# A change to a kernel

A Trainium2 kernel in Tile for eight cores. Each change is traced through the code before it is run; then its result is given, and at the end why.

## The inputs

From the reference program:

~~~python
D_MODEL = 2048
BATCH = 1
SEQ = 256
DEPTH = 2
POOL_WIDTH = D_MODEL // 2
POOL_WINDOWS = (2, 4, 8, 16)
POOL_GROUP = POOL_WIDTH // len(POOL_WINDOWS)
HEAD_DIM = 128
N_HEADS = (D_MODEL - POOL_WIDTH) // HEAD_DIM
N_KV = 2
GROUP_SIZE = N_HEADS // N_KV
ATT_WIDTH = N_HEADS * HEAD_DIM
KV_WIDTH = N_KV * HEAD_DIM
CMP_LEN = 32
CMP_STRIDE = 16
SLC_LEN = 64
SLC_TOPK = 16
WIN = 512
Q_BLOCK = 128
SLC_Q_CHUNK = 32
D_FF = -(-8 * D_MODEL // (3 * 256)) * 256
IN_COLS = POOL_WIDTH + ATT_WIDTH + 6 * KV_WIDTH + 3 * N_HEADS
NORM_EPS = 1e-6
NEG_INF = -1e30
FORCE_BONUS = 1e3
kernel_name = "hymba_pool_nsa_alibi_adaln_block"
_drawn_inputs = setup_float32
def setup_float32(seed: int = 0) -> dict:
    key = jax.random.key(0)
    ks = jax.random.split(key, 17)
    f32 = jnp.float32
    nrm = lambda k, shape, s: jax.random.normal(k, shape, f32) * s
    L = DEPTH
    return {
        "x": nrm(ks[0], (BATCH, SEQ, D_MODEL), 1.0),
        "c": nrm(ks[1], (BATCH, D_MODEL), 1.0),
        "w_ada": nrm(ks[2], (L, D_MODEL, 6 * D_MODEL), 0.5 * D_MODEL ** -0.5),
        "b_ada": nrm(ks[3], (L, 6 * D_MODEL), 0.02),
        "norm_g": 1.0 + nrm(ks[4], (L, 2, D_MODEL), 0.05),
        "w_in": nrm(ks[5], (L, D_MODEL, IN_COLS), D_MODEL ** -0.5),
        "q_gain": 1.0 + nrm(ks[6], (L, HEAD_DIM), 0.05),
        "k_gain": 1.0 + nrm(ks[7], (L, 3, HEAD_DIM), 0.05),
        "pe_cmp": nrm(ks[8], (L, 2, CMP_LEN, HEAD_DIM), 0.5),
        "w_cmp1": nrm(ks[9], (L, 2, CMP_LEN * HEAD_DIM, HEAD_DIM), (CMP_LEN * HEAD_DIM) ** -0.5),
        "w_cmp2": nrm(ks[10], (L, 2, HEAD_DIM, HEAD_DIM), HEAD_DIM ** -0.5),
        "w_pool": nrm(ks[11], (L, len(POOL_WINDOWS), POOL_GROUP, POOL_GROUP), POOL_GROUP ** -0.5),
        "pool_scale": 1.0 + nrm(ks[12], (L, POOL_WIDTH), 0.05),
        "w_out": nrm(ks[13], (L, D_MODEL, D_MODEL), D_MODEL ** -0.5),
        "w_gate_up": nrm(ks[14], (L, D_MODEL, 2 * D_FF), D_MODEL ** -0.5),
        "w_down": nrm(ks[15], (L, D_FF, D_MODEL), D_FF ** -0.5),
    }
def setup_float32(seed=0):
    import zlib
    import numpy as np
    out = dict(_drawn_inputs(seed))
    spreads = {}
    factors = {'q_gain': 8.0, 'k_gain': 8.0, 'pool_scale': 4.175}
    for name, (base, spread) in spreads.items():
        noise = np.random.default_rng([zlib.crc32(name.encode()), seed]).standard_normal(out[name].shape)
        drawn = base * np.exp(spread * noise) if base else spread * noise
        out[name] = __import__('jax').numpy.asarray(drawn.astype(out[name].dtype))
    for name, factor in factors.items():
        out[name] = (out[name] * factor).astype(out[name].dtype)
    return out
def setup_inputs():
    return {k: jnp.asarray(v).astype(jnp.bfloat16) for k, v in setup_float32(0).items()}
~~~

## The kernel

This version passes the check below. Parts that the changes do not touch are left out, as marked.

~~~python
import numpy as np
import ml_dtypes
import concourse.bass as bass
from concourse import mybir
ALL = ("core_a", "core_b", "hbm")
AF = mybir.ActivationFunctionType
OP = mybir.AluOpType
AX = mybir.AxisListType
BF = mybir.dt.bfloat16
F32 = mybir.dt.float32
GROUPS = [list(range(8))]
T, D, L = 256, 2048, 2
FF = 704
EPS = 1e-6
NEG = -1e30
BLOCKS = [[0], [1]]
WINDOW_BYTES = 850_000
ORDER = """
O:r0A0,r0B0,kvA0,kvB0,rcA0,rcB0,r1A0,r1B0,yrA0 00 01 mA- mB- i0 w6 kA0 kB0 kA0 kB0 kA0 kA0 kB0 pe qA0 qA0 kB0 kA0 w7
kA0 qA0 qB0 p0 kA0 uA0 kA0 kB0 kB0 aA0 uA0 02 qA0 qB0 kB0 uA0 aA0 aA0 qB0 uA0 uB0 uB0 kB0 uB0 aA0 aA0 aA0 uA0 uA0 aA0
aA0 qB0 aB0 uB0 aB0 aB0 w1 uB0 aB0 04 aB0 aB0 uB0 oA0 aB0 aB0 w2 oA0 oA0 oA0 03 oB0 i1 nA0 oB0 oB0 oB0 nB0 rA0 gA0 gA0
rB0 gB0 gB0 gA0 gA0 hA0 gA0 gA0 hA0 gA0 gA0 hA0 gA0 gA0 hA0 gA0 gB0 gB0 gB0 gB0 gA0 gB0 dA0 dA0 dA0 dA0 dA0 10 gB0 dA0
dA0 dA0 gB0 dA0 gB0 gB0 05 w2 11 gB0 sA0 O:r0A1,yrB0,kvA1,r0B1,rcA1,kvB1,r1A1,rdB1,r1B1 dB0 dB0 dB0 mA0 dB0 dB0 dB0
dB0 dB0 p1 dB0 kA1 qA1 kA1 kA1 kA1 sB0 mB0 kA1 kA1 qA1 kA1 kA1 uA1 uA1 qA1 uA1 uA1 12 kB1 aA1 qA1 kB1 kB1 qB1 aA1 aA1
kB1 aA1 13 uA1 kB1 kB1 qB1 aA1 aA1 kB1 uB1 kB1 uA1 qB1 aA1 aA1 uB1 qB1 uB1 uB1 aB1 14 uB1 aB1 aB1 aB1 oA1 oA1 oA1 oA1
aB1 nA1 uB1 w6 aB1 aB1 aB1 rA1 gA1 w2 gA1 gA1 w5 oB1 oB1 oB1 oB1 gA1 nB1 hA1 gA1 gA1 hA1 gA1 gA1
O:yrB1,y0A1,y1A1,frB1,f0A1,f1A1 rB1 hA1 gA1 gA1 gB1 gB1 gB1 gB1 gB1 hA1 gA1 gB1 gB1 gB1 gA1 gB1 gB1 LD dA1 gB1 gB1 dA1
dA1 dA1 dB1 dB1 dB1 dB1 dB1 dB1 dA1 dB1 dB1 dA1 dA1 dA1 dA1 dB1 15 dA1 sA1 sB1 fA1 fB1 sA1 fA1 w5
"""
LOADS = """
ada00 ada01 mn0 hg0 c10 q0 c20 u0 pl0 ada02 o0 ada03 ada04 gu00 gu2560 d0 ada05 ada10 ada11 mn1 hg1 c11 q1 c21
u1 pl1 ada12 o1 ada13 ada14 gu01 gu2561 ada15
"""
def input_shard_spec():
    return {
        "x": (None, None, ALL),
        "norm_g": (None, None, ALL),
        "w_out": (None, None, ALL),
        "w_down": (None, ALL, None),
        "w_pool": (None, ("core_a", "core_b"), None, "hbm"),
        "pool_scale": (None, ALL),
        "w_cmp1": (None, "core_b", None, None),
        "pe_cmp": (None, "core_b", None, None),
    }
def _tables():
    t = np.arange(T)
    alibi = np.zeros((8, 128, 2, 272), np.float32)
    end = np.arange(15) * 16 + 31
    for h in range(8):
        s = 2.0 ** -(h + 1)
        b = np.where(t[:, None] >= t[None, :], -s * (t[:, None] - t[None, :]), NEG)
        e = np.where(t[:, None] >= end[None, :], -s * (t[:, None] - end[None, :]), NEG)
        full = np.concatenate([b, e, np.zeros((T, 1))], 1)
        alibi[h] = full.reshape(2, 128, 272).transpose(1, 0, 2)
    pool = np.zeros((4, 128, 3, 128), np.float32)
    for gi, w in enumerate((2, 4, 8, 16)):
        lo = np.maximum(t + 1 - w, 0)
        cnt = (t + 1 - lo).astype(np.float32)
        a = ((t[:, None] >= lo[None, :]) & (t[:, None] <= t[None, :])) / cnt[None, :]
        a = a - np.eye(T)
        pool[gi, :, 0] = a[:128, :128]
        pool[gi, :, 1] = a[:128, 128:]
        pool[gi, :, 2] = a[128:, 128:]
    cols = np.zeros((8, 128, 16), np.float32)
    for c in range(8):
        r = c % 4
        isk = r in (0, 2)
        cols[c, :, 0] = -0.5 if isk else 0.0
        cols[c, :, 1] = 1.0 if r == 0 else 0.0
        cols[c, :, 2] = 1.0 if r == 2 else 0.0
        cols[c, :, 3] = 0.0 if isk else 1.0
        cols[c, :, 4] = (np.arange(128) >= 31).astype(np.float32)
        cols[c, :, 5] = 1.0
        cols[c, :, 6] = -0.5
        cols[c, :, 7] = -0.5
        for i in range(3):
            cols[c, 64 + i, 8 + i] = 1.0
    return alibi.astype(ml_dtypes.bfloat16), pool.astype(ml_dtypes.bfloat16), cols
def kernel(tc, ins, outs):
    nc = tc.nc
    out = outs[0]
    alibi_np, pool_np, cols_np = _tables()
    alibi_d = nc.inline_tensor(alibi_np, name="alibi_tab")
    pool_d = nc.inline_tensor(pool_np, name="pool_tab")
    cols_d = nc.inline_tensor(cols_np, name="cols_tab")
    ident_d = nc.inline_tensor(np.eye(128, dtype=np.float32), name="ident_tab")
    identb_d = nc.inline_tensor(np.eye(128, dtype=ml_dtypes.bfloat16), name="identb_tab")
    SYNC = mybir.DependencyInfo(mybir.DependencyClass.Sync, mybir.DependencyReason.DATA)
    stream = []
    def wdma(out_ap, in_ap, cost=1.0):
        d = nc.sync.dma_start(out=out_ap, in_=in_ap)
        n = 2 * cost
        for e in out_ap.shape:
            n *= e
        after = 0
        for prev, pn in reversed(stream):
            if after + n > WINDOW_BYTES:
                tc.add_manual_dep(d.ins, prev.ins.name, SYNC, reason="weight stream window")
                break
            after += pn
        stream.append((d, n))
        return d
    pid = nc.sync.partition_id()
    rr = pid % 4
    gg = pid // 4
    cst = tc.sbuf_pool(name="cst", bufs=1)
    wp = tc.sbuf_pool(name="wp", bufs=1)
    ap_ = tc.sbuf_pool(name="act", bufs=1)
    ps_acc = tc.psum_pool(name="ps_acc", bufs=4)
    ps_sm = tc.psum_pool(name="ps_sm", bufs=4)
    with cst as cst, wp as wp, ap_ as act, ps_acc as ps_acc, ps_sm as ps_sm:
        def acc(shape, dt=F32):
            return ps_acc.tile(shape, dt, name="acc", tag="acc")
        def small(shape, dt=F32):
            return ps_sm.tile(shape, dt, name="smps", tag="smps")
        vr = cst.tile([58, 128], BF, name="vr")
        cols = cst.tile([128, 16], F32, name="cols")
        xa = cst.tile([128, 2, 256], BF, name="xa")
        identb = cst.tile([128, 128], BF, name="identb")
        ident = cst.tile([128, 128], F32, name="ident")
        nc.scalar.dma_start(out=vr[0:16, :], in_=ins["c"].rearrange("o (k p) -> (o k) p", p=128))
        nc.scalar.dma_start(out=identb[:], in_=identb_d[:, :])
        nc.scalar.dma_start(out=xa[:], in_=ins["x"][0].rearrange("(t p) f -> p t f", p=128))
        nc.scalar.dma_start(out=ident[:], in_=ident_d[:, :])
        nc.scalar.dma_start(out=vr[40:48, :], in_=ins["norm_g"].rearrange("l i (f p) -> (l i f) p", p=128))
        nc.scalar.dma_start(out=vr[48:50, :], in_=ins["q_gain"][:, :])
        nc.scalar.dma_start(out=vr[50:56, :], in_=ins["k_gain"].rearrange("l i p -> (l i) p"))
        nc.scalar.dma_start(out=vr[56:58, :], in_=ins["pool_scale"][:, :])
        def pid_loads():
            for l in range(L):
                nc.sync.dma_start(
                    out=vr[16 + 12 * l : 28 + 12 * l, :],
                    in_=ins["b_ada"][l : l + 1, :].rearrange("o (j c e) -> (o j) c e", j=6, c=8)[:, bass.ds(pid, 1), :].rearrange(
                        "j c (f p) -> j (c f) p", p=128
                    ),
                )
            nc.sync.dma_start(out=cols[:], in_=cols_d[bass.ds(pid, 1)].rearrange("o p n -> p (o n)"))
        zb = cst.tile([32, 128], BF, name="zb")
        nc.gpsimd.memset(zb[:], 0.0)
        ones = cst.tile([128, 1], BF, name="ones")
        nc.vector.memset(ones[:], 1.0)
        W = [dict() for _ in range(L)]
        def load_ada(l, j):
            t = wp.tile([128, 16, 256], BF, name=f"ada{j}", tag=f"ada{j % 3}")
            src = ins["w_ada"][l, :, bass.ds(pid * 256 + j * 2048, 256)].rearrange("(k p) n -> p k n", p=128)
            for k0, k1 in ((0, 6), (6, 11), (11, 16)):
                wdma(t[:, k0:k1], src[:, k0:k1])
            W[l]["ada", j] = t
        def col(l, o, n):
            return ins["w_in"][l][:, bass.ds(o, n)].rearrange("(k p) n -> p k n", p=128)
        def load_hg(l):
            hg = wp.tile([128, 16, 67], BF, name="w_hg")
            wdma(hg[:, :, 0:64], col(l, (rr // 2) * 256 + gg * 128 + (rr % 2) * 64 + 2048, 64), 2.0)
            wdma(hg[:, :, 64:67], col(l, pid * 3 + 3584, 3), 2.0)
            W[l]["hg"] = hg
        def load_mn(l):
            mn = wp.tile([128, 16, 128], BF, name="w_mn")
            for h in (0, 4, 8, 12):
                wdma(mn[:, h : h + 4], col(l, rr * 256 + gg * 128 + 2560, 128)[:, h : h + 4], 2.0)
            W[l]["mn"] = mn
        def load_c1(l):
            c1 = wp.tile([128, 8, 2, 128], BF, name="w_c1")
            c1s = ins["w_cmp1"][l, 0].rearrange("(x s h p e) n -> s h p x (e n)", x=8, s=4, h=2, p=32)
            for s in range(4):
                wdma(
                    c1[32 * s : 32 * s + 32].rearrange("p x e n -> p x (e n)"),
                    c1s[s][bass.ds(rr % 2, 1)].rearrange("h p x m -> p (h x) m"),
                )
            W[l]["c1"] = c1
        def load_q(l):
            wq = wp.tile([128, 16, 128], BF, name="w_q")
            for h in (0, 4, 8, 12):
                wdma(wq[:, h : h + 4], col(l, pid * 128 + 1024, 128)[:, h : h + 4], 2.0)
            W[l]["q"] = wq
        def load_c2(l):
            c2 = wp.tile([128, 2, 128], BF, name="w_c2")
            wdma(c2[:], ins["w_cmp2"][l].rearrange("i p n -> p i n"))
            if l == 0:
                wdma(alibi[:], alibi_d[bass.ds(pid, 1)].rearrange("o p t n -> p (o t) n"))
                wdma(ptab[:], pool_d[bass.ds(pid // 2, 1)].rearrange("o p t n -> p (o t) n"))
            W[l]["c2"] = c2
        def load_u(l):
            wu = wp.tile([128, 16, 256], BF, name="w_u")
            for h, e in ((0, 5), (5, 10), (10, 16)):
                wdma(wu[:, h:e], col(l, (pid // 2) * 256, 256)[:, h:e])
            W[l]["u"] = wu
        def load_pl(l):
            wpl = wp.tile([128, 2, 128], BF, name="w_pl")
            wdma(wpl[:], ins["w_pool"][l, 0].rearrange("(k p) n -> p k n", p=128))
            W[l]["pl"] = wpl
        def load_out(l):
            wo = wp.tile([128, 16, 256], BF, name="w_o")
            src = ins["w_out"][l].rearrange("(k p) n -> p k n", p=128)
            for h, e in ((0, 5), (5, 10), (10, 16)):
                wdma(wo[:, h:e], src[:, h:e])
            W[l]["o"] = wo
        def load_gu(l, c0):
            cn, cw = (256, 256) if c0 == 0 else (448, 512)
            for h in range(2):
                t = wp.tile([128, 8, 2, cw], BF, name=f"w_gu{c0}_{h}")
                for k in range(0, 8, 2):
                    kk = h * 8 + k
                    s = ins["w_gate_up"][l, kk * 128 : (kk + 2) * 128, :].rearrange("(k p) (s c n) -> p k s c n", p=128, s=2, c=8)
                    for q in range(2):
                        wdma(t[:, k : k + 2, q, 0:cn], s[:, :, q, bass.ds(pid, 1), c0 : c0 + cn].rearrange("p k c n -> p k (c n)"))
                W[l].setdefault("gu", {})[c0, h] = t
        def load_down(l):
            ts = []
            wdma(last[0:64, :], ins["w_down"][l, 640:704, :])
            for q in range(4):
                t = wp.tile([128, 5, 512], BF, name=f"w_d{q}")
                src = ins["w_down"][l, 0:640, q * 512 : q * 512 + 512].rearrange("(k p) n -> p k n", p=128)
                wdma(t[:, 0:3], src[:, 0:3])
                wdma(t[:, 3:5], src[:, 3:5])
                ts.append(t)
            W[l]["d"] = (ts, last)
        last = cst.tile([128, 2048], BF, name="w_dl")
        nc.gpsimd.memset(last[64:128, :], 0.0)
        AT = []
        for b, blk in enumerate(BLOCKS):
            AT.append(cst.tile([128, 6, 128 * len(blk)], BF, name=f"A{b}"))
            nc.gpsimd.memset(AT[b][64:128, 5, :], 0.0)
        pe_raw = cst.tile([64, 64], BF, name="pe_raw")
        alibi = cst.tile([128, 2, 272], BF, name="alibi")
        ptab = cst.tile([128, 3, 128], BF, name="ptab")
# ... lines 226 to 241 left out
        vc = cst.tile([128, 58], F32, name="vc")
        nc.vector.tensor_copy(vc[:], vps[:])
        th = cst.tile([128, 16], F32, name="cth")
        nc.scalar.activation(th[:], vc[:, 0:16], AF.Tanh, scale=0.5)
        cs = cst.tile([128, 16], F32, name="cs")
        nc.vector.scalar_tensor_tensor(out=cs[:], in0=th[:], scalar=1.0, in1=vc[:, 0:16], op0=OP.add, op1=OP.mult)
        cond = cst.tile([128, 16], BF, name="cond")
        nc.vector.tensor_scalar(out=cond[:], in0=cs[:], scalar1=0.5, scalar2=None, op0=OP.mult)
        qg = cst.tile([128, 2], F32, name="qg")
        nc.vector.tensor_scalar(out=qg[:], in0=vc[:, 48:50], scalar1=128.0**-0.5, scalar2=None, op0=OP.mult)
        mg = cst.tile([128, 2], F32, name="mg")
# ... lines 253 to 258 left out
        peT = cst.tile([128, 2, 8, 2], BF, name="peT")
        perm = cst.tile([64, 2, 32], BF, name="perm")
# ... lines 261 to 265 left out
        X = []
        for b, blk in enumerate(BLOCKS):
            n = 128 * len(blk)
            xt = act.tile([128, 2, n], F32, name=f"x{b}_0")
            nc.vector.tensor_copy(xt[:], xps[:, :, blk[0] * 128 : blk[0] * 128 + n])
            X.append(xt)
        MOD = [dict() for _ in range(L)]
        def ada(l, j):
# ... lines 274 to 278 left out
            m = cst.tile([128, 2], F32, name=f"mod{l}_{j}")
# ... lines 280 to 287 left out
        SHAPE = dict(
# ... lines 289 to 300 left out
        BLK = {}
        def open_block(*keys):
            close_block()
            dst = []
            for nm, b in keys:
# ... lines 306 to 308 left out
                dst.append(pool.tile([64 if nm[0] == "f" and nm != "fr" else 128, 8, w(128)], BF, name=f"{nm}_{b}", tag=tag))
# ... lines 310 to 314 left out
        def close_block():
            ctx = BLK.pop("ctx", None)
            if ctx is not None:
                ctx.__exit__(None, None, None)
        def gather(key, src):
            dst, sem = BLK.pop(key)
            cc = BLK["cc"]
            inc = cc.remote_dma_broadcast_einops(
                dst[:].bitcast(mybir.dt.uint16), src.bitcast(mybir.dt.uint16), remote_sem=sem, repeat="R p f -> S p R f")
            cc.wait_inc(sem, inc, acquire=[dst[:]])
            return dst
        def alltoall(key, src):
            dst, sem = BLK.pop(key)
            cc = BLK["cc"]
            inc = cc.remote_dma_broadcast_einops(dst[:], src, remote_sem=sem, rearrange="R p S f -> S p R f")
            cc.wait_inc(sem, inc, acquire=[dst[:]])
            return dst
        def rsq(p, m, scale, expo, nm):
            n = p.shape[0]
            t = act.tile([n, m], F32, name=f"{nm}_ms")
            nc.vector.tensor_scalar(out=t[:], in0=p, scalar1=scale, scalar2=EPS, op0=OP.mult, op1=OP.add)
            o = act.tile([n, m], F32, name=f"{nm}_rs")
            nc.gpsimd.tensor_tensor(out=o[:], in0=t[:], in1=expo, op=OP.pow)
            return o
        def bcast(r, blk_n, nm, psum=None):
            p = small([128, 128 * blk_n])
            for i in range(blk_n):
                nc.tensor.matmul(p[:, i * 128 : i * 128 + 128], lhsT=r[:, i : i + 1].to_broadcast([128, 128]), rhs=ident[:], start=True, stop=True)
            return p
        def norm_begin(l, b, which):
            n = 128 * len(BLOCKS[b])
            w = 2 * (n + 1)
            snd = act.tile([128, w + 2 * len(BLOCKS[b])], BF, name=f"snd{b}")
            sq = act.tile([128, 2, n], BF, name=f"xsq{b}")
            gp = MOD[l][1 if which == 0 else 4]
            sv = snd[:, 0:w].rearrange("p (f n) -> p f n", f=2)
            return l, b, which, gp, snd, sv, sq
        def norm_part(st, ft):
            l, b, which, gp, snd, sv, sq = st
            n = 128 * len(BLOCKS[b])
            nc.scalar.activation(sq[:, ft, :], X[b][:, ft, :], AF.Square)
            nc.vector.tensor_scalar(out=sv[:, ft, 0:n], in0=X[b][:, ft, :], scalar1=gp[:, ft : ft + 1], scalar2=None, op0=OP.mult)
        def norm_finish(st):
            l, b, which, gp, snd, sv, sq = st
            nb = len(BLOCKS[b])
            w = 2 * (128 * nb + 1)
            p = small([128, nb])
            for i in range(nb):
                for ft in range(2):
                    nc.tensor.matmul(p[:, i : i + 1], lhsT=sq[:, ft, i * 128 : i * 128 + 128], rhs=ones[:], start=ft == 0, stop=ft == 1)
            sh = MOD[l][0 if which == 0 else 3]
            nc.vector.tensor_copy(sv[:, :, 128 * nb : 128 * nb + 1], sh[:].rearrange("p (f o) -> p f o", o=1))
            nc.vector.tensor_copy(snd[:, w : w + 2 * nb].bitcast(F32), p[:])
            R[b] = gather((f"r{which}", b), snd[:])
        def norm_all(l, b, which):
            st = norm_begin(l, b, which)
            for ft in range(2):
                norm_part(st, ft)
            norm_finish(st)
        def rstd(b, which):
# ... lines 375 to 378 left out
            ss = act.tile([128, nb], F32, name=f"ss{b}")
# ... lines 380 to 383 left out
            bc = act.tile([128, n], F32, name=f"rbc{which}_{b}", tag=f"rbc_{b}")
            nc.scalar.copy(bc[:], bp[:])
            BC[b] = bc
        def ktile(rcv, k, n):
            r, ft = k // 2, k % 2
            return rcv[:, r, ft * (n + 1) : ft * (n + 1) + n + 1]
        def proj_mm(b, lhs, m, half=None, p=None):
            n = 128 * len(BLOCKS[b])
            w = n + 1 if b == 0 else n
            if p is None:
                p = acc([128, n + 1])
            for k in range(16) if half is None else range(8 * half, 8 * half + 8):
                nc.tensor.matmul(p[0:m, 0:w], lhsT=lhs(k), rhs=ktile(R[b], k, n)[:, 0:w], start=k == 0, stop=k == 15)
            return p
        def proj_ev(l, b, p, m, nm):
            n = 128 * len(BLOCKS[b])
            if b == 0:
                bias = act.tile([128, 1], F32, name=f"{nm}_b")
                nc.vector.tensor_copy(bias[0:m], p[0:m, n : n + 1])
                KV[l]["bias", nm] = bias
            bias = KV[l]["bias", nm]
            t = act.tile([128, n], F32, name=f"{nm}_t{b}", tag={"u0": f"hg_t{b}", "u1": f"mn_t{b}", "q": f"gs{b}_0"}.get(nm, f"{nm}_t{b}"))
            nc.vector.tensor_tensor(out=t[0:m], in0=p[0:m, 0:n], in1=BC[b][0:m, :], op=OP.mult)
            return t, bias
        def headnorm(t, bias, b, gain, expo, dst, nm):
            nb = len(BLOCKS[b])
            n = 128 * nb
            sq = act.tile([128, n], BF, name=f"{nm}_sq{b}")
# ... lines 412 to 422 left out
        def pe_prep():
            peps = small([32, 2, 64], BF)
            for e in range(2):
                nc.tensor.transpose(peps[:, e, :], pe_raw[:, e:64:2], identb[0:64, 0:64])
            for s in range(4):
                nc.vector.tensor_copy(
                    peT[32 * s : 32 * s + 32].rearrange("p l x e -> p (l x) e"), peps[:].rearrange("p e (x s) -> p s x e", s=4)[:, s]
                )
        def pe_bias(l):
            p = small([128, 1])
            for i in range(16):
                nc.tensor.matmul(p[:], lhsT=W[l]["c1"][:, i // 2, i % 2, :], rhs=peT[:, l, i // 2, i % 2 : i % 2 + 1], start=i == 0, stop=i == 15)
            t = act.tile([128, 1], F32, name="hidpe")
            nc.vector.tensor_copy(t[:], p[:])
            KV[l]["hidpe"] = t
        KV = [dict() for _ in range(L)]
        R, BC = {}, {}
        def dims(b):
            n = 128 * len(BLOCKS[b])
            if len(BLOCKS) == 1:
                return n, 0, 15
            return (n, 0, 7) if b == 0 else (n, 7, 15)
        def kv_stage(l, b):
# ... lines 446 to 451 left out
            snd = act.tile([128, kvw], BF, name=f"kvs{b}")
# ... lines 453 to 482 left out
            kch = act.tile([128, 2, wn], BF, name=f"kch{b}")
            nc.scalar.copy(kch[:], kps[:])
            gr = act.tile([128, n], F32, name=f"gr{b}")
# ... lines 486 to 507 left out
            gt = act.tile([128, nb, 3], F32, name=f"gt{b}")
            nc.scalar.activation(gt[:], gp[:], AF.Tanh, scale=0.5)
            gates = act.tile([128, nb, 3], F32, name=f"gates{b}")
# ... lines 511 to 514 left out
        def q_stage(l, b):
            nb = len(BLOCKS[b])
            n = 128 * nb
            s2 = act.tile([128, 2 * n], BF, name=f"s2_{b}")
# ... lines 519 to 524 left out
            qT = act.tile([128, n], BF, name=f"qT{b}")
# ... lines 526 to 533 left out
        def u_stage(l, b):
# ... lines 535 to 541 left out
            uT = act.tile([128, 2, n], BF, name=f"uT{b}")
            tu, bu = proj_ev(l, b, pu0, 128, "u0")
            nc.scalar.activation(uT[:, 0, :], tu[:], AF.Identity, bias=bu[:])
            yield
            w1 = lambda k: W[l]["u"][:, k, 128 : 256]
            pu1 = proj_mm(b, w1, 128, 0)
            yield
            proj_mm(b, w1, 128, 1, pu1)
            tu, bu = proj_ev(l, b, pu1, 128, "u1")
            nc.scalar.activation(uT[:, 1, :], tu[:], AF.Identity, bias=bu[:])
# ... lines 552 to 556 left out
            z = act.tile([128, nb, 128], BF, name=f"z{b}")
            nc.scalar.copy(z[:], zp[:])
            KV[l]["z", b] = z
            yield
            pp = small([128, n])
            for i, tt in enumerate(BLOCKS[b]):
                o = pp[:, i * 128 : i * 128 + 128]
                zt = zfind(l, tt)
                if tt == 0:
                    nc.tensor.matmul(o, lhsT=zt, rhs=ptab[:, 0, :], start=True, stop=True)
                else:
                    nc.tensor.matmul(o, lhsT=zfind(l, 0), rhs=ptab[:, 1, :], start=True, stop=False)
                    nc.tensor.matmul(o, lhsT=zt, rhs=ptab[:, 2, :], start=False, stop=True)
            nc.vector.tensor_scalar(out=s2[:, 0:n], in0=pp[:], scalar1=vc[:, 56 + l : 57 + l], scalar2=None, op0=OP.mult)
        def zfind(l, tt):
            for b, blk in enumerate(BLOCKS):
                if tt in blk:
                    return KV[l]["z", b][:, blk.index(tt), :]
        def kfind(l, kt):
            for b, blk in enumerate(BLOCKS):
                if kt in blk:
                    return KV[l]["kv", b], KV[l]["v", b], blk.index(kt)
        def attend(l, b):
            n, jl, jh = dims(b)
            nj = jh - jl
            nb = n // 128
            s2, gates, qT, kcT = KV[l]["s2", b], KV[l]["gates", b], KV[l]["qT", b], KV[l]["kcT"]
            rk = KV[l]["rk", b]
            kv = act.tile([128, 4, n + 32], BF, name=f"kvg{b}")
            nc.vector.tensor_copy(
                kv[:].bitcast(mybir.dt.uint16), rk[:].bitcast(mybir.dt.uint16)[:, bass.ds(vslot, 4), :]
            )
            KV[l]["kv", b] = kv
            v = act.tile([128, nb, 2, 128], BF, name=f"v{b}")
            KV[l]["v", b] = v
            hv = kv[:, :, n : n + 2 * nj].bitcast(F32)
            hs = act.tile([128, 2, nj], F32, name=f"hs{b}")
            nc.vector.tensor_tensor(out=hs[:], in0=hv[:, 0:4:2, :], in1=hv[:, 1:4:2, :], op=OP.add)
            th = act.tile([128, 2, nj], F32, name=f"hth{b}")
            nc.scalar.activation(th[:], hs[:], AF.Tanh)
            hb = act.tile([128, 2, nj], BF, name=f"hb{b}")
            nc.vector.scalar_tensor_tensor(out=hb[:], in0=th[:], scalar=1.0, in1=hs[:], op0=OP.add, op1=OP.mult)
            yield
            SP = {}
            for i, tt in enumerate(BLOCKS[b]):
                nk = tt + 1
                sp = acc([128, 2, nk * 128])
                SP[i] = sp
                for s in range(2):
                    nc.tensor.matmul(sp[:, s, :], lhsT=identb[:], rhs=alibi[:, tt, 0 : nk * 128], start=True, stop=False)
                    for kt in range(nk):
                        kk, _, ki = kfind(l, kt)
                        nc.tensor.matmul(
                            sp[:, s, kt * 128 : kt * 128 + 128],
                            lhsT=qT[:, i * 128 : i * 128 + 128],
                            rhs=kk[:, 2 * s, ki * 128 : ki * 128 + 128],
                            start=False,
                            stop=kt == nk - 1,
                        )
            NM, SM, PP = {}, {}, {}
            for i, tt in enumerate(BLOCKS[b]):
                NM[i] = act.tile([128, 3], F32, name=f"nm{tt}")
                nc.vector.tensor_reduce(out=NM[i][:, 1:3], in_=SP[i][:], axis=AX.X, op=OP.max, negate=True)
            yield
            vps_ = small([128, nb, 2, 128], BF)
            for i in range(nb):
                for s in range(2):
                    nc.tensor.transpose(vps_[:, i, s, :], kv[:, 1 + 2 * s, i * 128 : i * 128 + 128], identb[:])
            kp = small([128, nj])
            nc.tensor.matmul(kp[:], lhsT=W[l]["c2"][:, 0, :], rhs=hb[:, 0, :], start=True, stop=True)
            ksq = act.tile([128, nj], BF, name=f"ksq{b}")
            nc.scalar.activation(ksq[:], kp[:], AF.Square)
            kf = act.tile([128, nj], F32, name=f"kf{b}")
            nc.vector.tensor_copy(kf[:], kp[:])
            vp = small([nj, 128])
            nc.tensor.matmul(vp[:], lhsT=hb[:, 1, :], rhs=W[l]["c2"][:, 1, :], start=True, stop=True)
            for i, tt in enumerate(BLOCKS[b]):
                nk = tt + 1
                SM[i] = act.tile([128, 3], F32, name=f"sm{tt}")
                PP[i] = act.tile([128, 2, nk * 128], BF, name=f"P{tt}")
                for s in range(2):
                    nc.scalar.activation(PP[i][:, s, :], SP[i][:, s, :], AF.Exp, bias=NM[i][:, 1 + s : 2 + s], accum_out=SM[i][:, 1 + s : 2 + s])
            nc.vector.tensor_copy(v[:], vps_[:])
            vcm = act.tile([nj, 128], BF, name=f"vcm{b}")
            nc.vector.tensor_copy(vcm[:], vp[:])
            KV[l]["cmp"].append((vcm, jl, jh))
            yield
            ss_ = small([nj, 1])
            nc.tensor.matmul(ss_[:], lhsT=ksq[:], rhs=ones[:], start=True, stop=True)
            r = rsq(ss_[:], 1, 1.0 / 128, cols[0:nj, 6:7], f"kc{b}")
            (tt,) = BLOCKS[b]
            nk = tt + 1
            P, sm, nm = PP[0], SM[0], NM[0]
            w = act.tile([128, 3], F32, name=f"w{tt}")
            nc.vector.reciprocal(w[:, 1:3], sm[:, 1:3])
            nc.vector.tensor_tensor(out=w[:, 1:3], in0=w[:, 1:3], in1=gates[:, 0, 1:3], op=OP.mult)
            for s in range(2):
                nc.vector.tensor_scalar(out=P[:, s, :], in0=P[:, s, :], scalar1=w[:, 1 + s : 2 + s], scalar2=None, op0=OP.mult)
            yield
            bp = small([128, nj])
            nc.tensor.matmul(bp[:], lhsT=r[:].to_broadcast([nj, 128]), rhs=ident[0:nj, 0:nj], start=True, stop=True)
            nc.vector.scalar_tensor_tensor(out=kcT[:, jl:jh], in0=kf[:], scalar=vc[:, 50 + 3 * l : 51 + 3 * l], in1=bp[:], op0=OP.mult, op1=OP.mult)
            tp = small([128, 2 * nk, 128], BF)
            for s in range(2):
                for kt in range(nk):
                    nc.tensor.transpose(tp[:, s * nk + kt, :], P[:, s, kt * 128 : kt * 128 + 128], identb[:])
            yield
            njt = 7 if b == 0 else 15
            cmps = KV[l]["cmp"][: (1 if njt == 7 else None)]
            cp = small([128, 16])
            nc.tensor.matmul(cp[:, 0:njt], lhsT=identb[:], rhs=alibi[:, tt, 256 : 256 + njt], start=True, stop=False)
            nc.tensor.matmul(cp[:, 0:njt], lhsT=qT[:], rhs=kcT[:, 0:njt], start=False, stop=True)
            nc.vector.tensor_reduce(out=nm[:, 0:1], in_=cp[:, 0:njt], axis=AX.X, op=OP.max, negate=True)
            Pc = act.tile([128, 16], BF, name=f"Pc{tt}")
            nc.scalar.activation(Pc[:, 0:njt], cp[:, 0:njt], AF.Exp, bias=nm[:, 0:1], accum_out=sm[:, 0:1])
            PT = act.tile([128, 2 * nk, 128], BF, name=f"PT{tt}")
            nc.vector.tensor_copy(PT[:], tp[:])
            nc.vector.reciprocal(w[:, 0:1], sm[:, 0:1])
            nc.vector.tensor_scalar(
                out=Pc[:, 0:njt], in0=Pc[:, 0:njt], scalar1=w[:, 0:1], scalar2=gates[:, 0, 0:1], op0=OP.mult, op1=OP.mult
            )
            yield
            tc_ = small([16, len(cmps), 128], BF)
            PTc = act.tile([16, len(cmps), 128], BF, name=f"PTc{tt}")
            for ci, (_, a0, a1) in enumerate(cmps):
                nc.tensor.transpose(tc_[0 : a1 - a0, ci, :], Pc[:, a0:a1], identb[:])
                nc.scalar.copy(PTc[0 : a1 - a0, ci, :], tc_[0 : a1 - a0, ci, :])
            yield
            op_ = small([128, 128])
            first = True
            for s in range(2):
                for kt in range(nk):
                    _, vv, vi = kfind(l, kt)
                    nc.tensor.matmul(op_[:], lhsT=vv[:, vi, s, :], rhs=PT[:, s * nk + kt, :], start=first, stop=False)
                    first = False
            for ci, (vcm_, a0, a1) in enumerate(cmps):
                nc.tensor.matmul(op_[:], lhsT=vcm_[:], rhs=PTc[0 : a1 - a0, ci, :], start=False, stop=ci == len(cmps) - 1)
            nc.scalar.copy(s2[:, n : n + 128], op_[:])
            KV[l]["rc", b] = gather(("rc", b), s2[:])
        def out_stage(l, b):
            n = 128 * len(BLOCKS[b])
            rc = KV[l]["rc", b]
            xn = act.tile([128, 2, n], F32, name=f"x{b}_1")
            old, X[b] = X[b], xn
            g1 = MOD[l][2]
            st = KV[l]["st1", b] = norm_begin(l, b, 1)
            for ft in range(2):
                p = acc([128, n])
                for s in range(2):
                    for r in range(8):
                        nc.tensor.matmul(
                            p[:],
                            lhsT=W[l]["o"][:, s * 8 + r, ft * 128 : ft * 128 + 128],
                            rhs=rc[:, r, s * n : s * n + n],
                            start=s == 0 and r == 0,
                            stop=s == 1 and r == 7,
                        )
                    if s == 0:
                        yield
                nc.vector.scalar_tensor_tensor(out=xn[:, ft, :], in0=p[:], scalar=g1[:, ft : ft + 1], in1=old[:, ft, :], op0=OP.mult, op1=OP.add)
                norm_part(st, ft)
                if ft == 0:
                    yield
        def tails(l, h, k):
            t = W[l]["gu"][256, h]
            nc.scalar.copy(t[:, k : k + 4, 0, 448:512], t[:, k : k + 4, 1, 384:448])
        def gu_rstd(l, b):
            rs = rstd(b, 1)
            next(rs)
            KV[l]["rs", b] = rs
        def gu_mm(l, b, p, i, h, k0, k1):
            n = 128 * len(BLOCKS[b])
            solo = b == 1 or i in (0, 1, 5)
            nw = n + 1 if b == 0 else n
            for k in range(k0, k1):
                g = W[l]["gu"][0 if i < 2 else 256, k // 8]
                c0 = i * 128 if i < 2 else i * 128 - 256
                lhs = g[:, k % 8, h if i < 5 else 0, c0 : c0 + 128]
                nc.tensor.matmul(p[:, h, 0:nw], lhsT=lhs, rhs=ktile(R[b], k, n)[:, 0:nw], start=k == 0 and solo, stop=k == 15 and (solo or h == 1))
        def gu_half(l, b):
            n = 128 * len(BLOCKS[b])
            for i in range(2, 6):
                p = KV[l]["gp", i] = (acc if i % 2 == 0 else small)([128, 2, n + 1])
                if i < 5:
                    nc.tensor.matmul(p[:], lhsT=zb[:], rhs=xa[0:32].rearrange("p t f -> p (t f)")[:, 0 : 2 * n + 2], start=True, stop=False)
                for h in range(2 if i < 5 else 1):
                    gu_mm(l, b, p, i, h, 0, 8)
                if i < 5:
                    yield
        def gu_stage(l, b):
            n = 128 * len(BLOCKS[b])
            A = AT[b]
            KV[l]["A", b] = A
            rs = KV[l]["rs", b]
            nw = n + 1 if b == 0 else n
            for i in range(6):
                if b == 0 and i >= 2:
                    p = KV[l]["gp", i]
                    for h in range(2 if i < 5 else 1):
                        gu_mm(l, b, p, i, h, 8, 16)
                        if h == 0 and i < 5:
                            yield
                else:
                    p = acc([128, 2, n + 1])
                    for h in range(2 if i < 5 else 1):
                        gu_mm(l, b, p, i, h, 0, 16)
                        if h == 0 and i < 5:
                            yield
                m = 128 if i < 5 else 64
                if i == 0:
                    for _ in rs:
                        pass
                bc = BC[b]
                if b == 0:
                    bb = act.tile([128, 3], F32, name="gub", tag=f"gub_{i}")
                    KV[l]["bb", i] = bb
                    if i < 5:
                        nc.vector.tensor_copy(bb[:, 0:2], p[:, :, n])
                    else:
                        nc.vector.tensor_copy(bb[0:m, 0:1], p[0:m, 0, n : n + 1])
                        nc.vector.tensor_copy(bb[0:m, 1:2], p[64 : 64 + m, 0, n : n + 1])
                    nc.vector.tensor_scalar(out=bb[0:m, 2:3], in0=bb[0:m, 0:1], scalar1=0.5, scalar2=None, op0=OP.mult)
                bb = KV[l]["bb", i]
                gs = act.tile([128, 2, n], F32, name=f"gs{b}", tag=f"gs{b}_{i % 2}")
                if i < 5:
                    nc.vector.tensor_tensor(out=gs[:], in0=p[:, :, 0:n], in1=bc[:].rearrange("p (o n) -> p o n", o=1).to_broadcast([128, 2, n]), op=OP.mult)
                else:
                    nc.vector.tensor_tensor(out=gs[0:m, 0, :], in0=p[0:m, 0, 0:n], in1=bc[0:m, :], op=OP.mult)
                    nc.vector.tensor_tensor(out=gs[0:m, 1, :], in0=p[64 : 64 + m, 0, 0:n], in1=bc[64 : 64 + m, :], op=OP.mult)
                th = act.tile([128, n], F32, name=f"th{b}", tag=f"th{b}_{i % 2}")
                nc.scalar.activation(th[0:m], gs[0:m, 0, :], AF.Tanh, scale=0.5, bias=bb[0:m, 2:3])
                gb = gs[:, 0, :]
                nc.scalar.activation(gb[0:m], gs[0:m, 0, :], AF.Identity, bias=bb[0:m, 0:1])
                if 2 <= i < 4 and KV[l].setdefault(("tails", i), b) == b:
                    tails(l, i - 2, 0)
                    tails(l, i - 2, 4)
                yield
                nc.vector.scalar_tensor_tensor(out=th[0:m], in0=th[0:m], scalar=1.0, in1=gb[0:m], op0=OP.add, op1=OP.mult)
                nc.vector.scalar_tensor_tensor(out=A[0:m, i, :], in0=gs[0:m, 1, :], scalar=bb[0:m, 1:2], in1=th[0:m], op0=OP.add, op1=OP.mult)
        def down_mm(l, b, out, s, ft, rhs):
            d, last = W[l]["d"]
            c0 = s * 256 + ft * 128
            for k in range(6):
                lhs = d[c0 // 512][:, k, c0 % 512 : c0 % 512 + 128] if k < 5 else last[:, c0 : c0 + 128]
                nc.tensor.matmul(out, lhsT=lhs, rhs=rhs(k), start=k == 0, stop=k == 5)
        def down_stage(l, b):
            A = KV[l]["A", b]
            snd = act.tile([128, 8, 256], BF, name=f"ys{b}", tag=f"b8_{b}")
            for s in range(8):
                p = acc([128, 2, 128])
                for ft in range(2):
                    down_mm(l, b, p[:, ft, :], s, ft, lambda k: A[:, k, :])
                (nc.scalar.copy if s % 2 else nc.vector.tensor_copy)(snd[:, s, :], p[:].rearrange("p f n -> p (f n)"))
                yield
            KV[l]["yr", b] = alltoall(("yr", b), snd[:])
        def sum_stage(l, b):
            n = 128
            rc = KV[l]["yr", b]
            xn = act.tile([128, 2, n], F32, name=f"x{b}_0")
            old, X[b] = X[b], xn
            g2 = MOD[l][5]
            if l + 1 < L:
                st = KV[l]["st0", b] = norm_begin(l + 1, b, 0)
            for ft in range(2):
                p = acc([128, n])
                for r in range(8):
                    nc.tensor.matmul(p[:], lhsT=identb[:], rhs=rc[:, r, ft * n : ft * n + n], start=r == 0, stop=r == 7)
                nc.vector.scalar_tensor_tensor(out=xn[:, ft, :], in0=p[:], scalar=g2[:, ft : ft + 1], in1=old[:, ft, :], op0=OP.mult, op1=OP.add)
                if l + 1 < L:
                    norm_part(st, ft)
        def final(b):
            snd = act.tile([128, 256], BF, name=f"fs{b}", tag=f"b8_{b}")
            p = small([128, 256])
            for ft in range(2):
                nc.tensor.transpose(p[:, ft * 128 : ft * 128 + 128], X[b][:, ft, :], ident[:])
            nc.vector.tensor_copy(snd[:], p[:])
            FIN.append((b * 128, 128, gather(("fr", b), snd[:])))
        def down_split(l, b):
            A = KV[l]["A", b]
            snd = act.tile([128, 2, 8, 128], BF, name=f"ys{b}", tag=f"b8_{b}")
            for h in range(2):
                for q in range(4):
                    p = acc([128, 2, 2, 64])
                    for j in range(2):
                        for ft in range(2):
                            down_mm(l, b, p[:, j, ft, :], 2 * q + j, ft, lambda k: A[:, k, 64 * h : 64 * h + 64])
                    (nc.scalar.copy if q % 2 else nc.vector.tensor_copy)(
                        snd[:, h, 2 * q : 2 * q + 2, :].rearrange("p s n -> p (s n)"), p[:].rearrange("p s f n -> p (s f n)")
                    )
                    yield
                KV[l]["yr", b, h] = alltoall((f"y{h}", b), snd[:, h])
                if h == 0:
                    yield
        def sum_split(l, b):
            g2 = MOD[l][5]
            xn = act.tile([128, 2, 128], F32, name=f"x{b}_0")
            old, X[b] = X[b], xn
            for h in range(2):
                rc = KV[l]["yr", b, h]
                p = acc([128, 2, 64])
                for r in range(8):
                    nc.tensor.matmul(p[:], lhsT=identb[:], rhs=rc[:, r, :], start=r == 0, stop=r == 7)
                for ft in range(2):
                    nc.vector.scalar_tensor_tensor(
                        out=xn[:, ft, 64 * h : 64 * h + 64], in0=p[:, ft, :], scalar=g2[:, ft : ft + 1], in1=old[:, ft, 64 * h : 64 * h + 64],
                        op0=OP.mult, op1=OP.add,
                    )
                if h == 0:
                    yield
        def final_split(b):
            for h in range(2):
                snd = act.tile([64, 256], BF, name=f"fs{b}", tag=f"b8_{b}" if h == 0 else f"gs{b}_1")
                p = small([64, 256])
                for ft in range(2):
                    nc.tensor.transpose(p[:, ft * 128 : ft * 128 + 128], X[b][:, ft, 64 * h : 64 * h + 64], ident[:])
                nc.vector.tensor_copy(snd[:], p[:])
                FIN.append((b * 128 + 64 * h, 64, gather((f"f{h}", b), snd[:])))
                if h == 0:
                    yield
        FIN = []
        def store(i, t0, n, src):
            eng = nc.sync if i % 2 == 0 else nc.scalar
            eng.dma_start(out=out[0, t0 : t0 + n, :].rearrange("p (r f) -> p r f", r=8), in_=src[:])
        expo2 = cst.tile([128, 2], F32, name="expo2")
        for i in range(2):
            nc.vector.tensor_copy(expo2[:, i : i + 1], cols[:, 0:1])
        def warm(n):
            p = small([128, 512])
            for _ in range(n):
                nc.tensor.matmul(p[:], lhsT=identb[:], rhs=xa[:].rearrange("p t f -> p (t f)"), start=True, stop=True)
        def run(g, n=1000):
            for _ in range(n):
                try:
                    next(g)
                except StopIteration:
                    return
        def go(seq, **gens):
            for w in seq.split():
                if w[0] == "w":
                    warm(int(w[1:]))
                elif w[:2] == "O:":
                    open_block(*((k[:2], "AB".index(k[2])) for k in w[2:].split(",")))
                elif w[0] in "0123456789":
                    ada(int(w[0]), int(w[1]))
                elif w in gens and callable(gens[w]):
                    gens[w]()
                else:
                    w, _, n = w.partition("*")
                    run(gens[w], int(n or 1))
            for w, g in gens.items():
                if not callable(g) and getattr(g, "gi_frame", None) is not None:
                    raise ValueError(f"stage {w} was left unfinished")
        def begin(l):
            KV[l]["kb"] = act.tile([64, 256], BF, name="kb")
            KV[l]["kcT"] = act.tile([128, 16], BF, name="kcT")
            KV[l]["cmp"] = []
        E = mybir.EngineType
        with tc.manual_schedule(engines={E.PE, E.DVE, E.Activation, E.Pool}):
            vslot = (nc.vector.partition_id() // 4) * 4
            gens = {}
            for l in range(L):
                for x, b in (("A", 0), ("B", 1)):
                    for nm, fn in dict(k=kv_stage, q=q_stage, u=u_stage, a=attend, g=gu_stage, d=down_stage).items():
                        gens[f"{nm}{x}{l}"] = fn(l, b)
                    if b == 0:
                        gens[f"h{x}{l}"] = gu_half(l, b)
                    gens[f"o{x}{l}"] = out_stage(l, b)
                    gens[f"n{x}{l}"] = lambda l=l, b=b: norm_finish(KV[l]["st1", b])
                    gens[f"r{x}{l}"] = lambda l=l, b=b: gu_rstd(l, b)
                    gens[f"s{x}{l}"] = lambda l=l, b=b: sum_stage(l, b)
                    gens[f"m{x}{l}"] = lambda l=l, b=b: norm_finish(KV[l]["st0", b])
                    gens[f"f{x}{l}"] = lambda b=b: final(b)
                    if (x, l) == ("A", L - 1):
                        gens["dA1"], gens["sA1"], gens["fA1"] = down_split(l, b), sum_split(l, b), final_split(b)
                gens[f"p{l}"] = lambda l=l: pe_bias(l)
                gens[f"i{l}"] = lambda l=l: begin(l)
            gens["pe"] = pe_prep
            gens["LD"] = lambda: load_down(1)
            gens["mA-"] = lambda: norm_all(0, 0, 0)
            gens["mB-"] = lambda: norm_all(0, 1, 0)
            go(ORDER, **gens)
            close_block()
# ... lines 939 to 941 left out
~~~

## The check

Each version is built for the chip and then run in the instruction-level simulator with its race detector on. The run must end, and the outputs must be finite and agree with the reference within bounds. A version can fail by a data race, a semaphore race, a deadlock, NaN or inf, wrong values, a read of memory that it has not written, or a refusal by the build. The simulator fills memory that was never written with NaN and refuses most reads of bytes that still belong to an earlier tile. Tile gives a tile its slot at its first write; tiles of one tag take their slots in the order in which the code first writes them, while other ready work may be reordered; a deadlock over slots is found when the kernel is built. The race detector takes semaphore waits and drains, with what follows from them, as order. Queue order serves between TensorE's matmuls and transposes, except in the row-tile case below; on another engine it does not order a compute instruction's write after an earlier compute instruction's read, whatever the distance. It also counts as data races, when nothing orders them, two engines on one PSUM bank and 32-partition quadrant, reads included; two matmuls from different row tiles of one tiling mode into one bank and quadrant; and two Pool instructions in which different Q7 cores both read or both write the same 16 partitions, the cores being counted from each operand's start partition. A wait on an engine's compute instruction covers its earlier compute instructions. Most reads of SBUF or PSUM bytes last written under another tensor's name are refused, padding included.

## Change 1, to the kernel above

~~~diff
--- before.py
+++ after.py
@@ -16,16 +16,16 @@
 BLOCKS = [[0], [1]]
 WINDOW_BYTES = 850_000
 ORDER = """
-O:r0A0,r0B0,kvA0,kvB0,rcA0,rcB0,r1A0,r1B0,yrA0 00 01 mA- mB- i0 w6 kA0 kB0 kA0 kB0 kA0 kA0 kB0 pe qA0 qA0 kB0 kA0 w7
-kA0 qA0 qB0 p0 kA0 uA0 kA0 kB0 kB0 aA0 uA0 02 qA0 qB0 kB0 uA0 aA0 aA0 qB0 uA0 uB0 uB0 kB0 uB0 aA0 aA0 aA0 uA0 uA0 aA0
-aA0 qB0 aB0 uB0 aB0 aB0 w1 uB0 aB0 04 aB0 aB0 uB0 oA0 aB0 aB0 w2 oA0 oA0 oA0 03 oB0 i1 nA0 oB0 oB0 oB0 nB0 rA0 gA0 gA0
-rB0 gB0 gB0 gA0 gA0 hA0 gA0 gA0 hA0 gA0 gA0 hA0 gA0 gA0 hA0 gA0 gB0 gB0 gB0 gB0 gA0 gB0 dA0 dA0 dA0 dA0 dA0 10 gB0 dA0
-dA0 dA0 gB0 dA0 gB0 gB0 05 w2 11 gB0 sA0 O:r0A1,yrB0,kvA1,r0B1,rcA1,kvB1,r1A1,rdB1,r1B1 dB0 dB0 dB0 mA0 dB0 dB0 dB0
-dB0 dB0 p1 dB0 kA1 qA1 kA1 kA1 kA1 sB0 mB0 kA1 kA1 qA1 kA1 kA1 uA1 uA1 qA1 uA1 uA1 12 kB1 aA1 qA1 kB1 kB1 qB1 aA1 aA1
-kB1 aA1 13 uA1 kB1 kB1 qB1 aA1 aA1 kB1 uB1 kB1 uA1 qB1 aA1 aA1 uB1 qB1 uB1 uB1 aB1 14 uB1 aB1 aB1 aB1 oA1 oA1 oA1 oA1
-aB1 nA1 uB1 w6 aB1 aB1 aB1 rA1 gA1 w2 gA1 gA1 w5 oB1 oB1 oB1 oB1 gA1 nB1 hA1 gA1 gA1 hA1 gA1 gA1
-O:yrB1,y0A1,y1A1,frB1,f0A1,f1A1 rB1 hA1 gA1 gA1 gB1 gB1 gB1 gB1 gB1 hA1 gA1 gB1 gB1 gB1 gA1 gB1 gB1 LD dA1 gB1 gB1 dA1
-dA1 dA1 dB1 dB1 dB1 dB1 dB1 dB1 dA1 dB1 dB1 dA1 dA1 dA1 dA1 dB1 15 dA1 sA1 sB1 fA1 fB1 sA1 fA1 w5
+O:r0A0,r0B0,kvA0,kvB0,rcA0,rcB0,r1A0,r1B0,yrA0 00 01 mA- mB- i0 w6 kA0 kA0 kB0 pe kA0 kB0 kB0 qA0 kA0 kA0 kB0 qA0 kA0
+kB0 p0 kA0 kB0 qA0 kB0 uA0 uA0 kA0 kB0 qB0 qB0 qB0 w1 uA0 aA0 qA0 02 aA0 aB0 qB0 aA0 uB0 uB0 aB0 uB0 aA0 aA0 aA0 uA0
+aB0 aB0 uA0 aA0 uA0 03 uB0 uB0 aB0 aA0 aB0 uB0 aB0 aB0 w4 04 oA0 oA0 oA0 oA0 oB0 nA0 oB0 oB0 oB0 nB0 rA0 gA0 i1 rB0
+hA0 gA0 hA0 hA0 hA0 gA0 gA0 gA0 gA0 gA0 gB0 gB0 gA0 gA0 gB0 gB0 gB0 gB0 gB0 gA0 gB0 gA0 gA0 gB0 w2 gB0 gB0 dA0 dA0 dA0
+dA0 dA0 dA0 dA0 dA0 dA0 gB0 05 11 dB0 dB0 sA0 O:r0A1,yrB0,kvA1,r0B1,rcA1,kvB1,r1A1,rdB1,r1B1 p1 dB0 dB0 dB0 10 mA0 dB0
+dB0 dB0 dB0 w5 kA1 kA1 kA1 kA1 sB0 qA1 kA1 kA1 mB0 qA1 kA1 kA1 uA1 uA1 qA1 12 uA1 uA1 qA1 kB1 w2 aA1 aA1 aA1 kB1 aA1
+kB1 kB1 uA1 aA1 LD aA1 kB1 kB1 uA1 qB1 aA1 kB1 aA1 kB1 qB1 uB1 uB1 qB1 uB1 uB1 qB1 14 oA1 aB1 oA1 aB1 oA1 oA1 aB1 13
+w1 nA1 aB1 aB1 aB1 uB1 w3 uB1 aB1 aB1 rA1 gA1 gA1 gA1 gA1 oB1 oB1 oB1 oB1 hA1 nB1 hA1 hA1 hA1 rB1 gA1 gA1 gA1 gB1 gB1
+gA1 gA1 gB1 gA1 gB1 gA1 gB1 gB1 gB1 gB1 gA1 gB1 gB1 gB1 gB1 dA1 dA1 O:yrB1,y0A1,y1A1,frB1,f0A1,f1A1 dA1 dA1 dB1 dA1
+dB1 dB1 dB1 dB1 dB1 dB1 dB1 dB1 dA1 dA1 dA1 dA1 15 sA1 dA1 sB1 fA1 fB1 sA1 fA1
 """
 LOADS = """
 ada00 ada01 mn0 hg0 c10 q0 c20 u0 pl0 ada02 o0 ada03 ada04 gu00 gu2560 d0 ada05 ada10 ada11 mn1 hg1 c11 q1 c21
@@ -741,6 +741,9 @@
                     nc.tensor.matmul(p[:], lhsT=zb[:], rhs=xa[0:32].rearrange("p t f -> p (t f)")[:, 0 : 2 * n + 2], start=True, stop=False)
                 for h in range(2 if i < 5 else 1):
                     gu_mm(l, b, p, i, h, 0, 8)
+                if i == 2 and KV[l].setdefault(("tails", 2), "h") == "h":
+                    tails(l, 0, 0)
+                    tails(l, 0, 4)
                 if i < 5:
                     yield
         def gu_stage(l, b):
~~~

### Trace

1. Hunk 1 replaces all of ORDER: calls move, `LD` moves into layer 1's attention, `O:` blocks open elsewhere, and all four `hA` calls now follow one another closely. It touches the lifetimes of acc/smps (4 slots each), the bufs=1 act tags (`hg_t`, `mn_t`, `gs`, `b8`, `rbc`), `last`, `w_d*` and the block keys. Hunk 2 adds to `gu_half`, at i=2, `tails(l, 0, 0)` and `tails(l, 0, 4)` behind the key `("tails", 2)`. It touches tile `gu[256, 0]`, columns 448:512 of side 0.

2. Hunk 2, who needs those bytes. `load_gu` writes columns 0:448 of each side. i=5 has `c0 = i * 128 - 256` = 384 and reads side 0, columns 384:512, so 448:512 must come from `tails`. In `gu_half`, i=5 runs k=0..7, which is tile `[256, 0]` only. Is it written first? Call 1 of `hA` traces i=2 and both tails (k 0:4 and 4:8); call 4 traces i=5. The ACT writes precede the PE reads, and Tile derives that RAW wait.

3. Is the copy made twice or skipped? The new test is `KV[l].setdefault(("tails", 2), "h") == "h"`. Layer 0: `hA0` call 1 precedes `gA0` call 6 (i=2) and `gB0` call 6. There, `setdefault(("tails", i), b) == b` compares "h" with 0 or 1 and skips. Layer 1: `hA1` call 1 comes after `gA1` call 4, before call 6. Half 1 keeps key `("tails", 3)`, set at `gA` call 8; i=5 reads half 1 at `gA` call 11 and `gB` call 11. Both follow it.

4. Operands: `nc.scalar.copy` SBUF to SBUF, bf16, source 384:448 of side 1, which was loaded. The i=2 matmuls read columns 0:128, disjoint from the target. ACT may wait for the gu256 load, and PE waits for that load too; the load needs only older releases.

5. Are all generators exhausted? `gu_stage` has 2*5+1 = 11 yields, so 12 calls: `gA0` 1+1+5+2+1+2=12; `gB0` 2+5+1+1+2+1=12; `gA1` 4+3+5=12; `gB1` 2+1+1+4+4=12. `gu_half`: 3 yields, 4 calls, both layers. `attend`: 7 yields, 8 calls, counted 8 for each of A0, B0, A1, B1. `out_stage`: 4 each. `down_stage`: dA0 3+6=9, dB0 2+3+1+3=9, dB1 1+8=9. `down_split`: 9 yields, 10 calls: 2+3+4+1=10. `sum_split` and `final_split`: 2 each. For the partly hidden stages, old and new counts agree: k 8, q 4, u 6.

6. Dictionary order. `p0` now follows kA0 call 6 and kB0 call 5; in the old order kA0 call 6 also came before `p0`, so no call up to 6 of the same code needs `hidpe`. First `aA0` follows qA0 call 3, as before; first `aB0` also follows qB0 call 3. In both layers aA call 3 appends to `cmp` before aB call 3. kcT[0:7] (aA call 5) precedes aB call 6. uA call 6 precedes aA call 8, which gathers s2, and uB call 6 precedes aB call 8, in both layers. For `bb`, gB's evict of i is call 2i+2 (11 for i=5); in layer 0 gB 3..7 follow gA 9, gB 8 follows gA 10, gB 9 onward follow gA 12. Layer 1 runs gB 1,2 after gA 7 and keeps the same lead.

7. MOD: 11 precedes `sA0` (norm_begin reads `MOD[1][1]`), 05 precedes it too, 10 precedes `mA0`. 04 precedes oA0 and 03 precedes nA0; 12 and 14 precede oA1; 13 precedes nA1; 15 precedes sA1.

8. Does `uA0 uA0 kA0` break the bufs=1 tag `hg_t0`? u0's tile is written before the last kA0 call, and a later hg read there would form a cycle. The old ORDER has `uB0 uB0 kB0`, with that kB0 its eighth call, of the same generator. Call 8 therefore reads no hg tile. mn_t is taken at u call 4, after all k calls. `gs{b}_0`, shared by q and i=0,2,4: layer 1's q calls follow layer 0's g calls.

9. Acc slots. Around layer 0's gate: gA0 i0, then hA i2, i0 freed at gA0 call 2, hA i4, then gA0 i1: at most 3. i2 is freed at gA0 call 6 before gB0 call 1. Layer 1: i2 and i4, and gB1's first tile after call 7: within 4. Attention in layer 0: uA's second tile, SP of B and uB's second tile make 3. oA1 interleaved with aB1 holds at most 2.

10. Small slots: hA holds i=3 and i=5; nB1's p, or an `rstd` broadcast, makes 3, or 4 if `rB` kept one over its yield (its body is partly hidden). attend call 3 opens vps_, kp, vp, and even with one tile from u that is 4. tp lives from call 5 to 6, and between those calls only aA0 call 8 opens a small tile beside aB0's, or `LD` intervenes. No fifth tile shows in the printed lines. k, q, u and open_block are partly left out, and nothing is assumed of them.

11. `LD` rewrites the one tile `last` and the four w_d tags. Are layer 0's readers past? dB0's ninth call precedes `w5 kA1`, and `LD` comes after aA1 call 5. WAR on `last` is therefore recorded in code order. Could the stream window close a cycle? LD hangs behind ada15, gu2561 and earlier loads. ada15 reuses the slot of ada12, read at `12`, before LD; ada13 and ada14 need `10` and `11`, both earlier; gu01 needs layer 0's gate matmuls, done. PE using 14 before 13, and 11 before 10, only waits for loads that need nothing later.

12. Blocks. yrA0 is sent at dA0 call 9, before the second `O:`; yrB0 at dB0 call 9, after it. nB1 (r1B1) and rcB1 precede the third `O:`; y0 is sent at dA1 call 5, after it, y1 at call 10, yrB1 at dB1 call 9. All gB1 calls, which read r1B1, now precede the third `O:`, where the old order had them after. sA1 call 1 reads only y0; its second half follows dA1 call 10. fA1 call 1 needs X columns 0:64 only, written by sA1 call 1; its second half follows sA1 call 2. `b8_0` passes from ys to fs after dA1's end.

13. R and BC: nA1 replaces R[0] after uA1, qA1 and kA1 have ended; nB1 replaces R[1] after uB1. `rbc` for the second norm is written at gA/gB call 2, after the first norm's users. AT[0] is rewritten by gA1 after dA0.

14. Weighing: every count closes and every new producer precedes its reader. The riskiest access is i=5 in `gu_half` reading columns 448:512 before any `gu_stage` copy; the added `tails(l, 0, 0)` and `tails(l, 0, 4)` at i=2 close it. What remains is slot pressure on smps in the partly hidden stages, where no cycle is shown. The forecast is that the version passes.

Verdict before the run: it passes the check (chance of passing: 88 in 100).

### Result

The version passed the check.

## Why change 1 passed

A near version read memory that it had not written, or went out of bounds:

~~~text
concourse.bass_interp.WorkerFailure: Worker process crashed during simulation: 1 (exit code 1), 2 (exit code 1), 3 (exit code 1), 4 (exit code 1), 5 (exit code 1), 6 (exit code 1), 7 (exit code 1), 8 (exit code 1)
Worker 1 raised RuntimeError: Attempt to read data for sbuf tensor w_gu256_0_212 (id: 34) accessed memory that's partially uninitialized
(The other workers' errors are in this exception's `raised`, and on stderr.)
~~~

From that version to this one:

~~~diff
--- before.py
+++ after.py
@@ -742,4 +742,7 @@
                 for h in range(2 if i < 5 else 1):
                     gu_mm(l, b, p, i, h, 0, 8)
+                if i == 2 and KV[l].setdefault(("tails", 2), "h") == "h":
+                    tails(l, 0, 0)
+                    tails(l, 0, 4)
                 if i < 5:
                     yield
~~~

The easiest place to break is the i=5 pass of `gu_half`. There `c0 = i * 128 - 256` gives 384, so `gu_mm` reads side 0, columns 384:512, of the `gu[256, 0]` tile. `load_gu` fills only columns 0:448 of each side; columns 448:512 of side 0 come from `tails` alone.

In the earlier ORDER, `gA0` had made ten calls before the fourth `hA0`, so the copy in `gu_stage` at i=2 (call 6) was already traced. The new ORDER has run all four `hA0` calls by the time `gA0` has made two. The added `tails(l, 0, 0)` and `tails(l, 0, 4)` run in the first `hA0` call, covering k 0:8. Tile then orders the ScalarE writes before the matmul reads. The `setdefault` key makes the later copy in `gu_stage` skip.

The near version differs only by those added lines. Its message says that a read of `w_gu256_0_212` found memory "partially uninitialized": the half-0 tile, with its tail missing. The reader is likely layer 0's i=5 matmul; the message does not name it. The rule comes from the code (who writes those columns first) and from the message (an unwritten read is refused).

On a chip. No chip run of this version is shown, and a pass in the simulator leaves that open.

The trace in hindsight. The forecast was right. Step 2 decided it: it named the 448:512 columns, the i=5 reader and the first `hA` call as writer; step 3 closed the double-copy doubt.

Step 10 is false in "nB1's p": `nB1` runs after only one `hA1` call, before i=3 and i=5 open, so beside them it adds nothing.

The recounted calls agree: 12 per gate stage, 9 for `dA0`, `dB0` and `dB1`, 10 for `dA1`. Steps 8, 9 and 10 lean on partly left-out stages (`kv_stage`, `q_stage`, `u_stage`, `rstd`). The pass settles their doubts about a slot cycle for this order.

To carry over. When a reordering moves a reader ahead of another stage that fills part of its tile, find who writes every column it reads and check that this write is traced first, in each layer. A once-only guard can then stop the old writer from repeating it.
